# A change to a kernel

A Trainium2 kernel in raw Bass. Each change is traced through the code before it is run; then its result is given, and at the end why.

## The inputs

From the reference program:

~~~python
D_MODEL = 1024
BATCH = 1
SEQ = 128
DEPTH = 2
DEC_BATCH = 1
DEC_SEQ = 256
PAST_LEN = 128
GRID_W = 64
N_HEADS = 8
N_KV_HEADS = 2
HEAD_DIM = 64
GQA_GROUP = N_HEADS // N_KV_HEADS
AXIS_ROPE_DIM = HEAD_DIM // 2
ROPE_THETA = 10000.0
Q_BLOCK = 128
ATT_Q = N_HEADS * HEAD_DIM
ATT_KV = N_KV_HEADS * HEAD_DIM
CONV_CH = 512
CONV_K = 31
FOURIER_GROUPS = 4
FOURIER_GROUP_CH = 128
FOURIER_CH = FOURIER_GROUPS * FOURIER_GROUP_CH
SGU_GROUPS = 4
SGU_GROUP_CH = 128
SGU_CH = SGU_GROUPS * SGU_GROUP_CH
CHUNK = 128
FFN_DIM = 2816
N_SUBLAYERS = 3
N_MOD = 3 * N_SUBLAYERS
EVEN_IN = ATT_Q + 2 * ATT_KV + 2 * CONV_CH
EVEN_OUT = ATT_Q + CONV_CH
ODD_IN = FOURIER_CH + 2 * SGU_CH
ODD_OUT = FOURIER_CH + SGU_CH
N_EVEN = (DEPTH + 1) // 2
N_ODD = DEPTH // 2
RMS_EPS = 1e-6
LN_EPS = 1e-5
kernel_name = 'hybrid_diffusion_prefix_trunk_step'
_drawn_inputs = setup_inputs
def setup_inputs(seed: int = 0) -> dict:
    key = jax.random.key(seed)
    ks = jax.random.split(key, 25)
    def nrm(k, shape, s):
        return jax.random.normal(k, shape, jnp.float32) * s
    return {
        'x_prompt': nrm(ks[0], (BATCH, SEQ, D_MODEL), 1.0),
        'x_sample': nrm(ks[1], (DEC_BATCH, DEC_SEQ, D_MODEL), 1.0),
        'cache_k': nrm(ks[2], (DEC_BATCH, N_EVEN, PAST_LEN, N_KV_HEADS, HEAD_DIM), 1.0),
        'cache_v': nrm(ks[3], (DEC_BATCH, N_EVEN, PAST_LEN, N_KV_HEADS, HEAD_DIM), 1.0),
        'c': nrm(ks[4], (DEC_BATCH, D_MODEL), 1.0),
        'c_ctx': nrm(ks[5], (D_MODEL,), 1.0),
        'w_mod': nrm(ks[6], (DEPTH, D_MODEL, N_MOD * D_MODEL), 0.3 * D_MODEL ** -0.5),
        'b_mod': nrm(ks[7], (DEPTH, N_MOD * D_MODEL), 0.01),
        'norm_g': 1.0 + nrm(ks[8], (DEPTH, N_SUBLAYERS, D_MODEL), 0.05),
        'ffn_w_in': nrm(ks[9], (DEPTH, 2, D_MODEL, 2 * FFN_DIM), D_MODEL ** -0.5),
        'ffn_w_out': nrm(ks[10], (DEPTH, 2, FFN_DIM, D_MODEL), FFN_DIM ** -0.5),
        'ev_w_in': nrm(ks[11], (N_EVEN, D_MODEL, EVEN_IN), D_MODEL ** -0.5),
        'ev_w_out': nrm(ks[12], (N_EVEN, EVEN_OUT, D_MODEL), EVEN_OUT ** -0.5),
        'q_norm_g': 1.0 + nrm(ks[13], (N_EVEN, HEAD_DIM), 0.05),
        'k_norm_g': 1.0 + nrm(ks[14], (N_EVEN, HEAD_DIM), 0.05),
        'conv_w': nrm(ks[15], (N_EVEN, CONV_K, CONV_CH), CONV_K ** -0.5),
        'conv_b': nrm(ks[16], (N_EVEN, CONV_CH), 0.01),
        'conv_norm_g': 1.0 + nrm(ks[17], (N_EVEN, CONV_CH), 0.05),
        'conv_norm_b': nrm(ks[18], (N_EVEN, CONV_CH), 0.01),
        'od_w_in': nrm(ks[19], (N_ODD, D_MODEL, ODD_IN), D_MODEL ** -0.5),
        'od_w_out': nrm(ks[20], (N_ODD, ODD_OUT, D_MODEL), ODD_OUT ** -0.5),
        'sgu_norm_g': 1.0 + nrm(ks[21], (N_ODD, SGU_CH), 0.05),
        'sgu_norm_b': nrm(ks[22], (N_ODD, SGU_CH), 0.01),
        'sgu_w': nrm(ks[23], (N_ODD, SGU_GROUPS, CHUNK, CHUNK), CHUNK ** -0.5),
        'sgu_b': 1.0 + nrm(ks[24], (N_ODD, SGU_GROUPS, CHUNK), 0.01),
    }
def setup_inputs(seed=0):
    import zlib
    import numpy as np
    out = dict(_drawn_inputs(seed))
    spreads = {}
    factors = {'cache_k': 8.0,
     'cache_v': 8.0,
     'b_mod': 3.836,
     'q_norm_g': 8.0,
     'conv_b': 8.0,
     'conv_norm_g': 8.0,
     'conv_norm_b': 8.0,
     'sgu_norm_g': 8.0,
     'sgu_norm_b': 8.0,
     'sgu_b': 8.0}
    for name, (base, spread) in spreads.items():
        noise = np.random.default_rng([zlib.crc32(name.encode()), seed]).standard_normal(out[name].shape)
        drawn = base * np.exp(spread * noise) if base else spread * noise
        out[name] = __import__('jax').numpy.asarray(drawn.astype(out[name].dtype))
    for name, factor in factors.items():
        out[name] = (out[name] * factor).astype(out[name].dtype)
    return out
~~~

## The kernel

This version passes the check below. Parts that the changes do not touch are left out, as marked.

~~~python
from contextlib import ExitStack
import numpy as np
import concourse.bass as bass
import concourse.mybir as mybir
FP32 = mybir.dt.float32
F32R = mybir.dt.float32r
ALU = mybir.AluOpType
ACT = mybir.ActivationFunctionType
AX = mybir.AxisListType
P = 128
D_MODEL, CTX, LAT, PAST = 1024, 128, 256, 128
TOK = CTX + LAT
TT = TOK // P
# ... lines 14 to 17 left out
HEADS, KV_HEADS, HD = 8, 2, 64
QT = HEADS * HD // P
GRID_W, THETA = 64, 10000.0
CONV_CH, CONV_K = 512, 31
CT = CONV_CH // P
PADW = CONV_K // 2
PAD_AT = [PADW, 2 * PADW + CTX]
PAD_N = 3 * PADW + TOK
CONV_N = PAD_N - (CONV_K - 1)
CONV_AT = [0, CTX + PADW]
N_MOD = 9
# ... lines 29 to 37 stand in the diff
STEP_TILES = [1, 2, 1, 2]
UNIT = 2048
HALF = UNIT // 2
# ... lines 41 to 63 left out
B_BMOD, B_CONV_B = 0, MODT
B_CN_G, B_CN_B, B_SN_G, B_SN_B = (B_CONV_B + CT * i for i in range(1, 5))
# ... lines 66 to 68 left out
F_CH, F_LAT, F_CTX, F_N = 0, 2 * P, 2 * P + 4 * LAT, 2 * P + 4 * LAT + 2 * P
def shape_constants():
    ident = np.eye(P, dtype=np.float32)
# ... lines 72 to 87 left out
    return (ident, np.ascontiguousarray(rope, dtype=np.float32), np.ascontiguousarray(fourier, dtype=np.float32))
# ... lines 89 to 98 left out
        layer, which = FFN_OF[s]
# ... lines 100 to 118 left out
def modulation_pairs(w_mod):
    w = w_mod[0, :, 0:2 * D_MODEL].reshape(KT, P, 2, KT, P).transpose(3, 1, 0, 2, 4)
    return np.ascontiguousarray(w, dtype=np.float32).reshape(KT, P, UNIT)
def columns(*vectors):
    return np.ascontiguousarray(np.concatenate([np.asarray(v, np.float32).reshape(-1, P) for v in vectors]).T)
def modulation_rows(w_mod):
# ... lines 125 to 131 stand in the diff
            return stack.enter_context(nc.sbuf_tensor(name, shape, dt))
        def sem(name):
            return ctx.enter_context(nc.semaphore(name))
        r = ExitStack()
        w_raw = sb("w_raw", [P, RING, UNIT], stack=r)
# ... lines 137 to 139 left out
        m_raw = sb("m_raw", [P, MRING, UNIT])
# ... lines 141 to 143 left out
        ident = sb("ident", [P, P])
        ones = sb("ones", [P, P])
        ones_mean = sb("ones_mean", [P, P])
        eps = sb("eps", [P, 1])
# ... lines 148 to 156 stand in the diff
        m_shift = sb("m_shift", [P, N_SUB, KT, 2])
        m_scale = sb("m_scale", [P, N_SUB, KT, 2])
# ... lines 159 to 172 left out
        p_raw = sb("p_raw", [P, KT - MRING, UNIT], stack=r)
# ... lines 174 to 176 left out
        xt_hi = sb("xt_hi", [P, KT, TOK + 2], F32R, r)
        xt_lo = sb("xt_lo", [P, KT, TOK + 2], F32R, r)
# ... lines 179 to 186 stand in the diff
        qk_sq = sb("qk_sq", [P, QT + 1, TOK], stack=r)
        v_raw = sb("v_raw", [P, TOK], stack=r)
        rope = sb("rope", [P, R_N], stack=r)
        pick_half = sb("pick_half", [P, 2], stack=r)
        rot = sb("rot", [P, QT + 1, LAT], stack=r)
        kdup = sb("kdup", [P, KV_HEADS, TOK + PAST], stack=r)
# ... lines 193 to 203 left out
        srec = sb("srec", [P, HEADS * TT], stack=r)
# ... lines 205 to 218 left out
        ps = ctx.enter_context(nc.psum_tensor("ps", [P, 8, 512], FP32))
# ... lines 220 to 234 left out
        vec_a_in, vectors_in = sem("vec_a_in"), sem("vectors_in")
        setup = sem("setup")
        pick_ready = sem("pick_ready")
# ... lines 238 to 244 left out
        dve_self = sem("dve_self")
# ... lines 246 to 250 left out
        e_in, e_zero, sig_done, glu_done, conv_done = (
            sem(n) for n in ("e_in", "e_zero", "sig_done", "glu_done", "conv_done"))
# ... lines 253 to 256 left out
            sem(n) for n in ("swap_done", "k_roped", "roped", "e_t", "e_tc", "kdup_done", "cache_out"))
        score_done, max_done, exp_done, rec_done, prob_done, pt_done, pt_copied, pv_done = (
# ... lines 259 to 265 stand in the diff
        ln_out = sem("ln_out")
        conv_summed, v_copied, rows_ready = sem("conv_summed"), sem("v_copied"), sem("rows_ready")
# ... lines 268 to 272 left out
        def slot(u):
            return u % RING
# ... lines 275 to 287 stand in the diff
        def _(sp):
            def load_unit(u, i=0):
                sp.wait_ge(unit_done, u + 1 + RING * i)
                sp.dma_start(w_raw[:, slot(u), :].unsqueeze(1),
                             w_units[bass.ds(u + i * RING, 1)].rearrange("u p n -> p u n")).then_inc(raw_in[slot(u)], 16)
            def load_pair(k):
                sp.dma_start(first_pair(k), w_pairs[k]).then_inc(pair_in[k], 16)
            def load_tile(n, i=0):
                sp.wait_ge(tile_used, n + 1 + sum(STEP_TILES) * i)
# ... lines 297 to 299 left out
            def load_ffn(s):
                u0, n = UNIT0[s], TILE0[s]
                if s == 0:
# ... lines 303 to 305 left out
                    load_pair(2)
                    load_unit(u0 + 1)
# ... lines 308 to 314 stand in the diff
                        sp.dma_start(cond_row(cnd), src.to_broadcast([P, D_MODEL])).then_inc(rows_in, 16)
                else:
# ... lines 317 to 337 left out
            sp.dma_start(cond_raw[:], cond_cols).then_inc(cond_in, 16)
            sp.dma_start(ident[:], k_ident).then_inc(const_in, 16)
            sp.dma_start(vec_a[:], cols_a).then_inc(vec_a_in, 16)
            for h in range(2):
                half = slice(h * KT // 2, (h + 1) * KT // 2)
                sp.dma_start(x[:, half, :], x_cols[:, half, :]).then_inc(x_in[h], 16)
# ... lines 344 to 347 left out
            sp.wait_ge(a_ready, 2 * KT)
            sp.wait_ge(unit_done, RING + UNIT0[1])
            for dst, src in ((rope[:], k_rope), (ck_nat[:], cache_k[0, 0].rearrange("t g d -> t (g d)")),
                             (v_nat[:, TT, :], cache_v[0, 0].rearrange("t g d -> t (g d)"))):
# ... lines 352 to 357 stand in the diff
            for j in range(M1_UNITS):
                load_unit(u + j)
                if j == 4:
                    sp.wait_ge(a_ready, 5 * KT)
                    sp.wait_ge(unit_done, RING + u + 2)
                    sp.dma_start(ws_nat[:], sgu_w[0].rearrange("g p q -> p g q")).then_inc(o_in, 16)
                    for h in range(2):
                        sp.dma_start(o_g[:, h, :], sgu_rows[h:h + 1, :].to_broadcast([P, CONV_CH])).then_inc(rows_ready, 16)
                if j == 5:
                    sp.dma_start(fourier[:], k_fourier).then_inc(o_in, 16)
                    for g in range(CT):
                        sp.dma_start(bs[:, g, :], sgu_b[0, g:g + 1, :].to_broadcast([P, P])).then_inc(o_in, 16)
            load_ffn(5)
            for d in range(KT):
                sp.wait_ge(x_ready, KT * N_SUB + d + 1)
                sp.dma_start(y_cols[:, d, :], x[:, d, :]).then_inc(out_done, 16)
            sp.wait_ge(out_done, 16 * KT)
            sp.wait_ge(cache_out, 32)
        @block.gpsimd
        def _(pool):
            nc.gpsimd.memset(cond[:], 0.0).then_inc(setup, 1)
            nc.gpsimd.memset(ones[:], 1.0).then_inc(setup, 1)
            nc.gpsimd.memset(ones_mean[:], 1.0 / CONV_CH).then_inc(setup, 1)
            nc.gpsimd.memset(eps[:], RMS_EPS).then_inc(setup, 1)
            def add_squares(n):
                for d in range(1, ADDED if n == 1 else KT):
# ... lines 384 to 387 left out
                    nc.gpsimd.tensor_tensor(n_acc[:], first, n_sq[:, d, :], ALU.add).then_inc(acc_done, 1)
# ... lines 389 to 391 left out
            nc.gpsimd.memset(padded[:], 0.0).then_inc(e_zero, 1)
            nc.gpsimd.memset(pick_half[:], 0.0).then_inc(e_zero, 1)
            pool.wait_ge(e_zero, 2)
# ... lines 395 to 400 stand in the diff
                    if m or j > 1:
                        pool.wait_ge(ln_added, (CT - 1) * m + j - 1)
                    nc.gpsimd.tensor_tensor(sq[:, 0, :], sq[:, 0, :], sq[:, j, :], ALU.add).then_inc(ln_added, 1)
# ... lines 404 to 410 left out
        def _(act):
# ... lines 412 to 417 left out
            def split(u, i=0):
                act.wait_ge(raw_in[slot(u)], 16 * (u // RING + 1) + 16 * i)
                act.wait_ge(unit_done, u + 1 + RING * i)
                nc.scalar.activation(w_hi[:, slot(u), :], w_raw[:, slot(u), :], ACT.Copy).then_inc(hi_done, 1)
            def preload(n, func):
                nc.scalar.activation(warm[:, n:n + 1], ones[:, 0:1], func)
            def norm_stats(n):
# ... lines 425 to 436 left out
                nc.scalar.activation(stat[:, 4:4 + TT], ps[:, 0, 0:TT], ACT.Sqrt, scale=1.0 / D_MODEL,
                                     bias=eps[:]).then_inc(root_done, 1)
            def norm(n, d0=0, d1=KT):
                for d in range(d0, d1):
                    for cnd, lo, hi in SEGS:
                        act.wait_ge(full_done, 2 * (KT * n + d) + cnd + 1)
                        nc.scalar.activation(a_hi[:, d, lo:hi], n_full[:, d, lo:hi], ACT.Identity,
                                             bias=m_shift[:, n, d, cnd:cnd + 1]).then_inc(a_hi_done, 1)
            def raw_norm(n, u0):
# ... lines 446 to 448 left out
                def high(d):
                    act.wait_ge(x_ready, KT * n + d + 1)
                    for cnd, lo, hi in SEGS:
                        ins = nc.scalar.activation(xt_hi[:, d, lo:hi], x[:, d, lo:hi], ACT.Copy,
                                                   scale=m_scale[:, n, d, cnd:cnd + 1])
# ... lines 454 to 461 left out
                nc.scalar.activation(stat[:, 4:4 + TT], ps[:, SUM_BANK_RAW, 0:TT], ACT.Sqrt, scale=1.0 / D_MODEL,
                                     bias=eps[:]).then_inc(root_done, 1)
# ... lines 464 to 469 left out
            def ffn(s):
                u0, f = UNIT0[s], FFN_AT[s]
                def raw_step(t):
                    act.wait_ge(raw_scaled, RAW_AT[s] + t + 1)
                    act.wait_ge(h_ready, FT * f + t + 1)
                    for cnd, lo, hi in SEGS:
                        at = V_COLS + 4 * t + cnd
# ... lines 477 to 520 left out
            def sigmoid(n, j):
                act.wait_ge(unit_done, RING + u + n + 1)
# ... lines 523 to 534 stand in the diff
                    m = 2 * (n - 1) + h
                    tile = (QT, None, 0, 1, 2, 3)[m]
                    dst = v_raw[:] if tile is None else qk[:, tile, :]
                    src = ps[:, QKV_BANK[n] + h, 0:TOK]
                    if tile is not None:
                        nc.scalar.activation(qk_sq[:, tile, :], src, ACT.Square).then_inc(qk_sq_done, 1)
                    if tile is None:
                        nc.scalar.activation(dst, src, ACT.Copy).then_inc(qk_copied, 1)
                    else:
                        col = B_KG if tile == QT else B_QG
                        nc.scalar.activation(dst, src, ACT.Copy, scale=vec_b[:, col:col + 1]).then_inc(qk_copied, 1)
            split(u + 2)
            split(u + 3)
# ... lines 548 to 554 stand in the diff
            nc.scalar.activation(v_nat[:, 0:TT, :], ps[:, 7, P:].rearrange("p (a b) -> p a b", a=TT),
                                 ACT.Copy).then_inc(e_tc, 1)
            for g in range(KV_HEADS):
                for o in range(2):
                    nc.scalar.activation(kdup[o * HD:(o + 1) * HD, g, TOK:], ps[g * HD:(g + 1) * HD, 7, 0:PAST],
                                         ACT.Copy, scale=HD ** -0.5).then_inc(kdup_done, 1)
            split(u + 6)
            qkv_evict(3)
            preload(6, ACT.Sqrt)
            act.wait_ge(qk_ms, 1)
# ... lines 565 to 571 stand in the diff
            for g in range(KV_HEADS):
                for o in range(2):
                    nc.scalar.activation(kdup[o * HD:(o + 1) * HD, g, 0:TOK], qk[g * HD:(g + 1) * HD, QT, :],
                                         ACT.Copy, scale=HD ** -0.5).then_inc(kdup_done, 1)
            act.wait_ge(e_t, 2)
            nc.scalar.activation(k_nat[:], ps[:, 3, 0:P], ACT.Copy).then_inc(e_tc, 1)
            act.wait_ge(e_tc, 2)
            act.dma_start(new_cache_k[0, 0].rearrange("t g d -> t (g d)"), k_nat[:]).then_inc(cache_out, 16)
            act.dma_start(new_cache_v[0, 0].rearrange("t g d -> t (g d)"), v_nat[:, 0, :]).then_inc(cache_out, 16)
            sigmoid(6, 3)
            preload(9, ACT.Exp)
            def mix_high(j):
                act.wait_ge(pv_done, TT * (j + 1))
                nc.scalar.activation(a_hi[:, j, :], ps[:, 0, 0:TOK], ACT.Copy).then_inc(mix_hi, 1)
            def width(m):
                return CTX if m % TT == 0 else LAT + PAST
            def flipped_copy(m):
                if m:
                    act.wait_ge(pv_done, m)
                for h in range(2):
                    act.wait_ge(pt_done, 2 * m + h + 1)
                    nc.scalar.activation(prob_t[:, h, 0:width(m)], ps[:, 6 + h, 0:width(m)], ACT.Copy).then_inc(pt_copied, 1)
            for m in range(PAIR_STEPS):
                act.wait_ge(max_done, m + 1)
                if m == 1:
                    act.wait_ge(glu_done, CT)
                if m >= 2:
                    act.wait_ge(pt_done, 2 * (m - 1))
                for h in range(2):
                    n = 2 * m + h
                    ins = nc.scalar.activation(probs(m)[:, h, 0:width(m)], ps[:, SCORE_BANK[m % 2] + h, 0:width(m)], ACT.Exp,
                                               bias=smaxn[:, n:n + 1], scale=stat_row[:, n:n + 1], accum_out=ssum[:, n:n + 1])
                ins.then_inc(exp_done, 1)
                if m >= 4 and (m - 4) % TT == 0:
                    mix_high((m - 4) // TT)
# ... lines 607 to 619 stand in the diff
            mix_high(QT - 1)
            split(u + 9)
            def layer_norm_root(m, src):
                for j in range(CT):
                    act.wait_ge(ln_xc, CT * m + j + 1)
                    nc.scalar.activation(qk_sq[:, j, :] if m == 0 else o_sq[:, j, :], src[:, j, :],
# ... lines 626 to 630 left out
            for j in range(CT):
                act.wait_ge(ln_y, j + 1)
                nc.scalar.activation(qk[:, j, :], qk_sq[:, j, :], ACT.Silu, bias=vec_b[:, B_CN_B + j:B_CN_B + j + 1],
                                     scale=vec_b[:, B_CN_G + j:B_CN_G + j + 1]).then_inc(ln_out, 1)
                act.wait_ge(ln_out, j + 1)
                nc.scalar.activation(a_hi[:, QT + j, :], qk[:, j, :], ACT.Copy).then_inc(mix_hi, 1)
# ... lines 637 to 646 left out
            for j in range(CT):
                act.wait_ge(raw_scaled, RAW_AT[4] + j + 1)
                for cnd, lo, hi in SEGS:
                    at = V_COLS + 2 * j + cnd
# ... lines 651 to 682 left out
            for g in range(CT):
                act.wait_ge(o_four, g + 1)
                for _, lo, hi in SEGS:
                    nc.scalar.activation(a_hi[:, g, lo:hi], ps[:, FOUR_BANK[g], lo:hi], ACT.Copy,
                                         scale=float((hi - lo) * P) ** -0.5).then_inc(mix_hi, 1)
# ... lines 688 to 693 left out
        def _(dve):
            self_n = [0]
            def mark(ins):
                ins.then_inc(dve_self, 1)
                self_n[0] += 1
                return self_n[0]
            def split(u, i=0):
                dve.wait_ge(hi_done, u + 1 + RING * i)
                nc.vector.tensor_tensor(w_lo[:, slot(u), :], w_raw[:, slot(u), :], w_hi[:, slot(u), :].bitcast(FP32),
                                        ALU.subtract).then_inc(lo_done, 1)
# ... lines 704 to 724 left out
            def bias(s, which):
# ... lines 726 to 809 left out
            def ffn(s):
                u0, f, n = UNIT0[s], FFN_AT[s], TILE0[s]
                def raw_steps():
# ... lines 813 to 818 left out
                    for t in range(2):
                        dve.wait_ge(dve_self, ups[t])
                        dve.wait_ge(silu_done, FT * f + t + 1)
                        for cnd, lo, hi in SEGS:
                            at = V_COLS + 4 * t + 2 + cnd
# ... lines 824 to 849 left out
                for rounds, with_tiles in ROUNDS[s]:
                    with dve.Fori(0, rounds) as i:
                        for b in range(RING):
                            at = n + sum(STEP_TILES[:b])
# ... lines 854 to 878 left out
            dve.sem_inc(lo_done, RING)
            dve.sem_inc(tile_used, TRING)
# ... lines 881 to 887 stand in the diff
            dve.wait_ge(x_in[0], 16)
            dve.sem_inc(x_ready, KT // 2)
            for d in range(1, KT):
# ... lines 891 to 896 left out
                nc.vector.tensor_tensor(n_acc[:], n_sq[:, 0, :] if d == 1 else n_acc[:], n_sq[:, d, :],
                                        ALU.add).then_inc(first_sums, 1)
            part_copy(0)
            inverse_rms(0)
            dve.wait_ge(dve_self, biased)
# ... lines 902 to 914 left out
            for k in range(2, KT):
# ... lines 916 to 919 left out
                low(0, k)
# ... lines 921 to 927 stand in the diff
            u = UNIT0[1]
            tap_at = {}
            def taps(j, k0, k1):
                for k in range(k0, k1):
                    if k == 0:
                        ins = nc.vector.tensor_scalar(conv[:, j, :], padded[:, j, 0:CONV_N], conv_wt[:, j, 0:1],
                                                      vec_b[:, B_CONV_B + j:B_CONV_B + j + 1], ALU.mult, ALU.add)
                    else:
                        dve.wait_ge(dve_self, tap_at[j])
                        ins = nc.vector.scalar_tensor_tensor(conv[:, j, :], padded[:, j, k:k + CONV_N],
                                                             conv_wt[:, j, k:k + 1], conv[:, j, :], ALU.mult, ALU.add)
                    if k < CONV_K - 1:
                        tap_at[j] = mark(ins)
                    else:
                        ins.then_inc(conv_done, 1)
            def glu_mul(j):
                dve.wait_ge(sig_done, j + 1)
                dve.wait_ge(e_zero, 1)
                for sgm, lo, hi in SEGS:
                    ins = nc.vector.tensor_tensor(padded[:, j, PAD_AT[sgm]:PAD_AT[sgm] + hi - lo],
                                                  e_sig[:, j % 2, lo:hi], ps[:, GLU_BANK[j], lo:hi], ALU.mult)
                ins.then_inc(glu_done, 1)
# ... lines 950 to 956 stand in the diff
            taps(0, 5, 16)
            split(u + 5)
            taps(0, 16, 24)
            split(u + 6)
            taps(0, 24, 28)
            NS = 2 * TT * (QT + 1)
            dve.wait_ge(qk_stat, 1)
            nc.vector.tensor_scalar(stat[:, 0:NS], ps[:, 6, 0:NS], 1.0 / HD, RMS_EPS, ALU.mult, ALU.add).then_inc(qk_ms, 1)
            taps(0, 28, 30)
            dve.wait_ge(qk_root, 1)
            dve.wait_ge(dve_self, mark(nc.vector.reciprocal(stat_row[:, 0:NS], stat_row[:, 0:NS])))
# ... lines 968 to 972 left out
            dve.wait_ge(glu_done, 2)
# ... lines 974 to 977 left out
            def rotate(at, lo, hi, bank):
                n = hi - lo
                dve.wait_ge(swap_done, at)
                return mark(nc.vector.tensor_tensor(qk[:, lo:hi, CTX:], ps[:, bank, 0:n * LAT].rearrange("p (c b) -> p c b", c=n),
                                                    rope[:, R_SIN:R_SIN + LAT].unsqueeze(1).to_broadcast([P, n, LAT]), ALU.mult))
            def rotated(lo, hi):
                return nc.vector.tensor_tensor(qk[:, lo:hi, CTX:], qk[:, lo:hi, CTX:], rot[:, lo:hi, :], ALU.add)
            dve.wait_ge(e_in, 48)
            dve.wait_ge(qk_copied, QT + 2)
            dve.wait_ge(dve_self, cosines(0, QT))
            for i in range(2):
# ... lines 989 to 1000 stand in the diff
            glu_mul(2)
            def attention(m):
                width = CTX if m % TT == 0 else LAT + PAST
                bank = SCORE_BANK[m % 2]
                dve.wait_ge(score_done, m + 1)
                at = slice(2 * m, 2 * m + 2)
                dve.wait_ge(dve_self, mark(nc.vector.tensor_reduce(smax[:, at], ps[:, bank:bank + 2, 0:width], axis=AX.X,
                                                                   op=ALU.max)))
                nc.vector.scalar_tensor_tensor(smaxn[:, at], smax[:, at], -1.0, stat_row[:, at], ALU.mult,
                                               ALU.mult).then_inc(max_done, 1)
# ... lines 1011 to 1051 stand in the diff
                for j in range(CT):
                    for sgm, lo, hi in SEGS:
                        ins = nc.vector.tensor_tensor(dst[:, j, lo:hi], src[:, j, at[sgm]:at[sgm] + hi - lo],
                                                      ps[:, 4, lo:hi], ALU.subtract)
                    ins.then_inc(ln_xc, 1)
            def layer_norm_scale(m, sums, diag):
                dve.wait_ge(ln_stat, m + 1)
                nc.vector.tensor_scalar(stat[:, 0:TT], sums, 1.0 / CONV_CH, LN_EPS, ALU.mult, ALU.add).then_inc(ln_ms, 1)
                dve.wait_ge(ln_root, m + 1)
                dve.wait_ge(dve_self, mark(nc.vector.reciprocal(stat[:, 8:8 + TT], stat_row[:, 0:TT])))
# ... lines 1062 to 1069 left out
            for j in range(CT):
                nc.vector.tensor_tensor(qk_sq[:, j, :].rearrange("p (a b) -> p a b", a=TT),
                                        qk[:, j, :].rearrange("p (a b) -> p a b", a=TT),
                                        ps[:, 1:1 + TT, TOK:], ALU.mult).then_inc(ln_y, 1)
# ... lines 1074 to 1145 left out
        def _(pe):
            mm = nc.tensor.matmul
# ... lines 1148 to 1194 left out
            def mod_sums(k):
# ... lines 1196 to 1198 left out
                for t in range(KT):
                    j = t % 4
                    ins = mm(ps[32 * j:32 * j + 32, SUM_BANK[k % 2], 0:PAIR], cond[:, t, :],
                             first_pair(k)[:, t * PAIR:(t + 1) * PAIR], start=t < 4, stop=t >= 4)
                ins.then_inc(mod_used, 1)
            def mod_columns(k):
                pe.wait_ge(part_copied, k + 1)
# ... lines 1206 to 1212 stand in the diff
                    ins = mm(out[:, tt:tt + 1], src[:, tt * P:(tt + 1) * P], ones[:, 0:1], start=(k == 0 and tt == 0),
                             stop=last, skip_group_check=True)
                return ins
            def spread(bank, diag):
                for tt in range(TT):
                    ins = mm(ps[:, bank, tt * P:(tt + 1) * P], ones[:], diag[:, tt, :], start=True, stop=True)
# ... lines 1219 to 1281 left out
            def proj_out(u, kt0, d0, last, ready, order=range(4), beside={}):
                pe.wait_ge(lo_done, RING + u + 1)
                for n, d in enumerate(order):
                    for k in range(4):
                        if n == 0:
                            pe.wait_ge(mix_ready, ready + k + 1)
                        at = k * 4 + d
# ... lines 1289 to 1296 left out
            def proj_out_by_row(u, kt0, d0, ready):
                pe.wait_ge(lo_done, RING + u + 1)
                for k in range(4):
                    pe.wait_ge(mix_ready, ready + k + 1)
                    for d in range(4):
                        at = k * 4 + d
# ... lines 1303 to 1376 left out
            pe.wait_ge(glu_done, 1)
# ... lines 1378 to 1386 left out
            pe.wait_ge(glu_done, 2)
            swap(*SWAP_BANKS[2])
            nc.tensor.transpose(ps[:, 3, 0:P], qk[:, QT, 0:CTX], ident[:]).then_inc(e_t, 1)
            pe.wait_ge(qk_ms, 1)
            in_unit(u + 6, GLU_BANK[3])
            pe.wait_ge(glu_done, 3)
# ... lines 1393 to 1407 stand in the diff
                if m >= 2:
                    pe.wait_ge(exp_done, m - 1)
                for h in range(2):
                    o = h * HD
                    ins = mm(ps[:, SCORE_BANK[m % 2] + h, 0:keys.stop - keys.start], qk[o:o + HD, j, tt * P:(tt + 1) * P],
# ... lines 1413 to 1422 stand in the diff
                        ins = nc.tensor.transpose(ps[:, 6 + h, k * P:(k + 1) * P], probs(m)[:, h, k * P:(k + 1) * P], ident[:])
                    ins.then_inc(pt_done, 1)
            def values(m):
# ... lines 1426 to 1430 left out
                for k, v in enumerate(tiles):
                    for h in range(2):
                        ins = mm(ps[h * HD:(h + 1) * HD, 0, tt * P:(tt + 1) * P],
                                 v_nat[:, v, (j // 2) * HD:(j // 2 + 1) * HD], prob_t[:, h, k * P:(k + 1) * P],
                                 start=k == 0, stop=k == len(tiles) - 1)
# ... lines 1436 to 1451 stand in the diff
                ins.then_inc(ln_mean_done, 1)
# ... lines 1453 to 1455 left out
            def means_beside():
                pe.wait_ge(conv_summed, 1)
# ... lines 1458 to 1524 left out
            for g in range(CT):
# ... lines 1526 to 1530 left out
                for cs in range(2):
                    z = slice(g * 2 * P + cs * P, g * 2 * P + (cs + 1) * P)
                    for lt in range(2):
                        at = F_LAT + (2 * lt + cs) * LAT
# ... lines 1535 to 1551 left out
QKV_BANK = {1: 2, 2: 4, 3: 0}
# ... lines 1553 to 1558 left out
V_COLS = 16
BUSY_OPENING = 22
# ... lines 1561 to 1566 stand in the diff
_VECTORS = ["b_mod", "norm_g", "conv_b", "conv_norm_g", "conv_norm_b", "sgu_norm_g", "sgu_norm_b", "q_norm_g", "k_norm_g"]
_PROJECTIONS = ["ffn_w_in", "ffn_w_out", "ev_w_in", "ev_w_out", "od_w_in", "od_w_out"]
_OUTS = [(P, KT, TOK), (1, 1, CTX, KV_HEADS, HD), (1, 1, CTX, KV_HEADS, HD)]
def kernel(**inputs):
# ... lines 1571 to 1578 left out
    tokens = np.concatenate([np.asarray(inputs["x_prompt"])[0], np.asarray(inputs["x_sample"])[0]])
    named["x_cols"] = np.ascontiguousarray(tokens.reshape(TOK, KT, P).transpose(2, 1, 0), dtype=np.float32)
    named["cond_cols"] = columns(inputs["c_ctx"], inputs["c"])
    vectors = {n: np.asarray(inputs[n]) for n in _VECTORS}
    named["cols_a"] = columns(vectors["b_mod"][0], vectors["norm_g"])
    named["cols_b"] = columns(vectors["b_mod"][1], *(vectors[n] for n in _VECTORS[2:7]),
# ... lines 1585 to 1590 stand in the diff
        args.append(nc.dram_tensor(f"in_{name}", a.shape, mybir.dt.from_np(a.dtype), kind="ExternalInput").ap())
    for i, shape in enumerate(_OUTS):
# ... lines 1593 to 1595 left out
    y, new_cache_k, new_cache_v = (result.results[0][f"out_{i}"] for i in range(len(_OUTS)))
    y = np.ascontiguousarray(y.transpose(2, 1, 0)).reshape(1, TOK, D_MODEL)
    return y[:, :CTX], y[:, CTX:], new_cache_k, new_cache_v
~~~

## The check

Each version is built for the chip and then run in the instruction-level simulator with its race detector on. The run must end, and the outputs must be finite and agree with the reference within bounds. A version can fail by a data race, a semaphore race, a deadlock, NaN or inf, wrong values, a read of memory that it has not written, or a refusal by the build. The simulator fills memory that was never written with NaN and refuses most reads of bytes that still belong to an earlier tile.

## Change 1, to the kernel above

~~~diff
--- before.py
+++ after.py
@@ -29,9 +29,12 @@
 N_SUB = 6
 MODT = N_MOD * KT
 RMS_EPS, LN_EPS = 1e-6, 1e-5
-DVE_TILES = CT - 1
-DIAGS = 21
-LAST_DVE_TAPS = 6
+COND_GROUP = 32
+DVE_TILES = 2
+QUADS = 8
+GROUPS = 4
+PAD_W = PAD_N + 1
+QUAD_N = PAD_W - (P // COND_GROUP - 1)
 RING = 4
 MRING = 5
 TRING = 6
@@ -125,7 +128,7 @@
     w = w_mod.transpose(0, 2, 1).reshape(2 * MODT, P, D_MODEL)[FIRST_TILES:]
     return np.ascontiguousarray(w, dtype=np.float32)
 def build(nc, cache_k, cache_v, c, c_ctx, sgu_w, sgu_b, k_ident, k_rope, k_fourier, w_units, w_pairs, w_rows,
-          x_cols, cond_cols, cols_a, cols_b, conv_cols, sgu_rows, y_cols, new_cache_k, new_cache_v):
+          x_cols, cond_cols, cols_a, cols_b, conv_cols, sgu_rows, conv_quads, y_cols, new_cache_k, new_cache_v):
     ctx = ExitStack()
     with ctx:
         def sb(name, shape, dt=FP32, stack=ctx):
@@ -148,9 +151,10 @@
         vec_a = sb("vec_a", [P, A_ROWS])
         vec_b = sb("vec_b", [P, B_ROWS])
         conv_wt = sb("conv_wt", [P, CT, CONV_K])
+        quad_wt = sb("quad_wt", [P, CT - DVE_TILES, GROUPS, QUADS])
         cond = sb("cond", [P, KT, COND_ROWS])
         cond_raw = sb("cond_raw", [P, 2 * KT])
-        mod_pick = sb("mod_pick", [P, 2])
+        mod_pick = sb("mod_pick", [P, COND_GROUP])
         mod_part = sb("mod_part", [P, 2, PAIR])
         scale_bias = sb("scale_bias", [P, KT])
         mod_cols = sb("mod_cols", [P, 2 * MODT, 2])
@@ -179,8 +183,7 @@
         r.close()
         r = ExitStack()
         e_diag = sb("e_diag", [P, TT, P], stack=r)
-        tap_diag = sb("tap_diag", [P, DIAGS, P], stack=r)
-        padded = sb("padded", [P, CT, PAD_N], stack=r)
+        padded = sb("padded", [P, CT, PAD_W], stack=r)
         conv = sb("conv", [P, CT, CONV_N], stack=r)
         e_sig = sb("e_sig", [P, 2, TOK], stack=r)
         qk = sb("qk", [P, QT + 1, TOK], stack=r)
@@ -259,7 +262,9 @@
             sem(n) for n in ("score_done", "max_done", "exp_done", "rec_done", "prob_done", "pt_done", "pt_copied",
                              "pv_done"))
         mix_hi, mix_ready = sem("mix_hi"), sem("mix_ready")
-        diag_ready, tap_used = sem("diag_ready"), sem("tap_used")
+        quad_in = [sem(f"quad_in{i}") for i in range(CT - DVE_TILES)]
+        quad_ready, quad_used, quad_out, half_scaled = (
+            sem(n) for n in ("quad_ready", "quad_used", "quad_out", "half_scaled"))
         ln_mean_done, ln_xc, ln_sq, ln_stat, ln_ms, ln_root, ln_diag, ln_bc, ln_y = (
             sem(n) for n in ("ln_mean_done", "ln_xc", "ln_sq", "ln_stat", "ln_ms", "ln_root",
                              "ln_diag", "ln_bc", "ln_y"))
@@ -275,13 +280,17 @@
         def probs(m):
             return e_sig if m % 2 else prob
         def conv_sum():
-            return rot[:].rearrange("p a b -> p (a b)")[:, 0:CONV_N]
+            return padded[:, 0, 0:CONV_N]
         def mod_rows(b):
             return m_raw[:, b // 2, b % 2 * D_MODEL:(b % 2 + 1) * D_MODEL]
         def cond_row(cnd):
             return mod_rows(TRING + cnd)
         def row_products():
             return mod_rows(TRING + 2)
+        def quad_x(i):
+            return m_raw[:, i, 0:GROUPS * QUAD_N].rearrange("p (g n) -> p g n", g=GROUPS)
+        def quad_w(i):
+            return m_raw[:, 2, i * UNIT // 2:(i + 1) * UNIT // 2].rearrange("p (q c) -> p q c", c=COND_GROUP)
         def first_pair(k):
             return m_raw[:, k, :] if k < MRING else p_raw[:, k - MRING, :]
         @block.sync
@@ -308,7 +317,7 @@
                     for k in range(3, KT):
                         load_pair(k)
                     load_unit(u0 + 2)
-                    for dst, src in ((vec_b[:], cols_b), (conv_wt[:], conv_cols)):
+                    for dst, src in ((vec_b[:], cols_b), (conv_wt[:], conv_cols), (quad_wt[:], conv_quads)):
                         sp.dma_start(dst, src).then_inc(vectors_in, 16)
                     sp.wait_ge(mod_used, MRING)
                     for cnd, src in enumerate((c_ctx.unsqueeze(0), c)):
@@ -352,6 +361,15 @@
                 sp.dma_start(dst, src).then_inc(e_in, 16)
             for n in range(5, M0_UNITS):
                 load_unit(u + n)
+                if n not in QUAD_LOAD:
+                    continue
+                i = QUAD_LOAD.index(n)
+                j = QUAD_TILES[i]
+                sp.wait_ge(glu_done, j + 1)
+                for k in range(P // COND_GROUP):
+                    for g in range(GROUPS):
+                        sp.dma_start(quad_x(i)[k * COND_GROUP:(k + 1) * COND_GROUP, g, :],
+                                     padded[g * COND_GROUP:(g + 1) * COND_GROUP, j, k:k + QUAD_N]).then_inc(quad_in[i], 16)
             load_ffn(2)
             load_ffn(3)
             u = UNIT0[4]
@@ -395,6 +413,14 @@
             nc.gpsimd.memset(pick_half[0:HD, 0:1], 1.0).then_inc(e_zero, 1)
             nc.gpsimd.memset(pick_half[HD:P, 1:2], 1.0).then_inc(e_zero, 1)
             pool.wait_ge(e_zero, 4)
+            pool.wait_ge(vectors_in, 48)
+            pool.wait_ge(pick_ready, 1)
+            for i in range(CT - DVE_TILES):
+                nc.gpsimd.tensor_tensor(quad_w(i),
+                                        mod_pick[:].unsqueeze(1).to_broadcast([P, GROUPS * QUADS, COND_GROUP]),
+                                        quad_wt[:, i].rearrange("p g q -> p (g q)").unsqueeze(2)
+                                        .to_broadcast([P, GROUPS * QUADS, COND_GROUP]), ALU.mult).then_inc(quad_ready, 1)
+            pool.wait_ge(quad_ready, 2)
             def add_channel_squares(m, sq):
                 for j in range(1, CT):
                     pool.wait_ge(ln_sq, CT * m + j + 1)
@@ -523,12 +549,11 @@
                 if j >= 2:
                     act.wait_ge(glu_done, j - 1)
                 nc.scalar.activation(e_sig[:, j % 2, :], ps[:, GLU_BANK[j] + 1, 0:TOK], ACT.Sigmoid).then_inc(sig_done, 1)
-            def tap_diags(k0, k1):
-                for k in range(k0, k1):
-                    if k >= DIAGS + LAST_DVE_TAPS:
-                        act.wait_ge(tap_used, k - DIAGS - LAST_DVE_TAPS + 1)
-                    nc.scalar.activation(tap_diag[:, k % DIAGS, :], ident[:], ACT.Copy,
-                                         scale=conv_wt[:, CT - 1, k:k + 1]).then_inc(diag_ready, 1)
+            def quad_evict(i):
+                j = QUAD_TILES[i]
+                act.wait_ge(quad_used, QUADS * (i + 1))
+                nc.scalar.activation(conv[:, j, :], ps[:, 1, 0:CONV_N], ACT.Identity,
+                                     bias=vec_b[:, B_CONV_B + j:B_CONV_B + j + 1]).then_inc(quad_out, 1)
             def qkv_evict(n):
                 act.wait_ge(unit_done, RING + u + n + 1)
                 for h in range(2):
@@ -548,7 +573,6 @@
             sigmoid(0, 0)
             split(u + 4)
             qkv_evict(1)
-            tap_diags(LAST_DVE_TAPS, LAST_DVE_TAPS + 6)
             split(u + 5)
             qkv_evict(2)
             act.wait_ge(e_t, 1)
@@ -565,7 +589,6 @@
             nc.scalar.activation(stat_row[:, 0:30], stat[:, 0:30], ACT.Sqrt).then_inc(qk_root, 1)
             split(u + 7)
             sigmoid(4, 1)
-            tap_diags(LAST_DVE_TAPS + 6, LAST_DVE_TAPS + DIAGS)
             split(u + 8)
             sigmoid(5, 2)
             act.wait_ge(k_roped, 1)
@@ -607,13 +630,10 @@
                 if m:
                     flipped_copy(m - 1)
                 act.wait_ge(rec_done, m + 1)
-                for h in range(2):
-                    n = 2 * m + h
-                    ins = nc.scalar.activation(probs(m)[:, h, 0:width(m)], probs(m)[:, h, 0:width(m)], ACT.Copy,
-                                               scale=srec[:, n:n + 1])
-                ins.then_inc(prob_done, 1)
-                k = LAST_DVE_TAPS + DIAGS + m
-                tap_diags(k, min(k + 1, CONV_K))
+                nc.scalar.activation(probs(m)[:, 0, 0:width(m)], probs(m)[:, 0, 0:width(m)], ACT.Copy,
+                                     scale=srec[:, 2 * m:2 * m + 1]).then_inc(prob_done, 1)
+                if m in QUAD_OUT:
+                    quad_evict(QUAD_OUT.index(m))
             flipped_copy(PAIR_STEPS - 1)
             preload(7, ACT.Sqrt)
             act.wait_ge(pv_done, PAIR_STEPS)
@@ -881,7 +901,7 @@
             dve.sem_inc(prod_done, RING)
             dve.sem_inc(h_ready, 1)
             dve.wait_ge(const_in, 16)
-            nc.vector.tensor_reduce(mod_pick[:], ident[:].rearrange("p (a b) -> p b a", a=4)[:, 0:2, :], axis=AX.X,
+            nc.vector.tensor_reduce(mod_pick[:], ident[:].rearrange("p (a b) -> p b a", a=4), axis=AX.X,
                                     op=ALU.add).then_inc(pick_ready, 1)
             dve.wait_ge(vec_a_in, 16)
             biased = mark(nc.vector.tensor_scalar(scale_bias[:], vec_a[:, A_BMOD + KT:A_BMOD + 2 * KT], 1.0, None, ALU.add))
@@ -921,7 +941,7 @@
                 if k + 1 < KT:
                     first_modulation(k + 1)
             split(2)
-            dve.wait_ge(vectors_in, 32)
+            dve.wait_ge(vectors_in, 48)
             ffn(0)
             inverse_rms(1)
             norm(1)
@@ -950,7 +970,7 @@
             split(u + 2)
             glu_mul(0)
             split(u + 3)
-            dve.wait_ge(vectors_in, 32)
+            dve.wait_ge(vectors_in, 48)
             dve.wait_ge(glu_done, 1)
             taps(0, 0, 5)
             split(u + 4)
@@ -989,12 +1009,10 @@
                 a = rotate(i + 1, *SWAP_BANKS[i])
             dve.wait_ge(dve_self, a)
             rotated(0, QT).then_inc(roped, 1)
-            taps(1, 0, 2)
             dve.wait_ge(qk_bc, 1)
             nc.vector.tensor_tensor(qk[:, QT, :], qk[:, QT, :], ps[:, BC_BANK_K, 0:TOK], ALU.mult).then_inc(qk_normed, 1)
             dve.wait_ge(qk_normed, 1)
             a = cosines(QT, QT + 1)
-            taps(1, 2, 9)
             dve.wait_ge(dve_self, a)
             dve.wait_ge(dve_self, rotate(3, *SWAP_BANKS[2]))
             rotated(QT, QT + 1).then_inc(k_roped, 1)
@@ -1011,41 +1029,38 @@
             def reciprocals(m):
                 dve.wait_ge(exp_done, m + 1)
                 nc.vector.reciprocal(srec[:, 2 * m:2 * m + 2], ssum[:, 2 * m:2 * m + 2]).then_inc(rec_done, 1)
+            def scale_second(m):
+                width = CTX if m % TT == 0 else LAT + PAST
+                dve.wait_ge(rec_done, m + 1)
+                nc.vector.tensor_scalar(probs(m)[:, 1, 0:width], probs(m)[:, 1, 0:width], srec[:, 2 * m + 1:2 * m + 2], None,
+                                        ALU.mult).then_inc(half_scaled, 1)
             def mix_low(j, src):
                 dve.wait_ge(mix_hi, j + 1)
                 nc.vector.tensor_tensor(a_lo[:, j, :], src, a_hi[:, j, :].bitcast(FP32), ALU.subtract).then_inc(mix_ready, 1)
-            last = CT - 1
-            rest = [1, 2] * (CONV_K - 9) + [2, last] * LAST_DVE_TAPS + [2] * (9 - LAST_DVE_TAPS)
-            at = {1: 9, 2: 0, last: 0}
-            def more_taps(n):
-                for j in rest[:n]:
-                    taps(j, at[j], at[j] + 1)
-                    at[j] += 1
-                del rest[:n]
-            dve.wait_ge(glu_done, 3)
             split(u + 8)
-            more_taps(6)
+            taps(2, 0, 7)
             glu_mul(3)
             attention(0)
             attention(1)
             dve.wait_ge(glu_done, CT)
             for m in range(PAIR_STEPS):
                 reciprocals(m)
+                scale_second(m)
                 if m >= 4 and (m - 4) % TT == 0:
                     mix_low((m - 4) // TT, ps[:, 0, 0:TOK])
                 if 1 <= m < PAIR_STEPS - 1:
                     attention(m + 1)
-                more_taps(5)
-            assert not rest
-            dve.wait_ge(conv_done, DVE_TILES)
-            dve.wait_ge(dve_self, tap_at[last])
-            a = mark(nc.vector.tensor_tensor(conv_sum(), conv[:, 0, :], conv[:, 1, :], ALU.add))
-            dve.wait_ge(tap_used, CONV_K - LAST_DVE_TAPS)
-            b = mark(nc.vector.tensor_tensor(conv[:, last, :], conv[:, last, :], ps[:, 1, 0:CONV_N], ALU.add))
+                k = 7 + 2 * m + min(m, 3)
+                taps(2, min(k, CONV_K), min(k + 2 + (m < 3), CONV_K))
+                if m == PAIR_STEPS - 2:
+                    dve.wait_ge(conv_done, DVE_TILES)
+                    a = mark(nc.vector.tensor_tensor(conv_sum(), conv[:, 0, :], conv[:, 2, :], ALU.add))
+                    dve.wait_ge(dve_self, a)
+                    dve.wait_ge(quad_out, 1)
+                    a = mark(nc.vector.tensor_tensor(conv_sum(), conv_sum(), conv[:, 1, :], ALU.add))
             dve.wait_ge(dve_self, a)
-            dve.wait_ge(dve_self, mark(nc.vector.tensor_tensor(conv_sum(), conv_sum(), conv[:, 2, :], ALU.add)))
-            dve.wait_ge(dve_self, b)
-            nc.vector.tensor_tensor(conv_sum(), conv_sum(), conv[:, last, :], ALU.add).then_inc(conv_summed, 1)
+            dve.wait_ge(quad_out, 2)
+            nc.vector.tensor_tensor(conv_sum(), conv_sum(), conv[:, 3, :], ALU.add).then_inc(conv_summed, 1)
             mix_low(QT - 1, ps[:, 0, 0:TOK])
             def layer_norm(m, src, dst, sq, at):
                 dve.wait_ge(ln_mean_done, m + 1)
@@ -1206,7 +1221,7 @@
                 if k:
                     pe.wait_ge(first_mods, k)
                 for q in range(PAIR_TILES):
-                    ins = mm(ps[:, 7, 2 * q:2 * q + 2], mod_part[:, k % 2, q * P:(q + 1) * P], mod_pick[:], start=True, stop=True)
+                    ins = mm(ps[:, 7, 2 * q:2 * q + 2], mod_part[:, k % 2, q * P:(q + 1) * P], mod_pick[:, 0:2], start=True, stop=True)
                 ins.then_inc(cols_done, 1)
             def token_sums(out, src, k, last):
                 for tt in range(TT):
@@ -1393,15 +1408,22 @@
             pe.wait_ge(roped, 1)
             pe.wait_ge(kdup_done, 8)
             pe.wait_ge(e_tc, 2)
-            tap = [LAST_DVE_TAPS]
-            def conv_taps(n):
-                for k in range(tap[0], min(tap[0] + n, CONV_K)):
-                    pe.wait_ge(diag_ready, k - LAST_DVE_TAPS + 1)
-                    if k == LAST_DVE_TAPS:
-                        pe.wait_ge(glu_done, CT)
-                    mm(ps[:, 1, 0:CONV_N], tap_diag[:, k % DIAGS, :], padded[:, CT - 1, k:k + CONV_N], start=k == LAST_DVE_TAPS,
-                       stop=k == CONV_K - 1).then_inc(tap_used, 1)
-                    tap[0] = k + 1
+            quad = [0]
+            def conv_quads_of(n):
+                for k in range(quad[0], quad[0] + n):
+                    i, q = k // QUADS, k % QUADS
+                    if q == 0:
+                        pe.wait_ge(quad_in[i], 16 * GROUPS * (P // COND_GROUP))
+                        pe.wait_ge(quad_ready, i + 1)
+                        if i:
+                            pe.wait_ge(quad_out, i)
+                        else:
+                            pe.wait_ge(glu_done, CT)
+                    for g in range(GROUPS):
+                        ins = mm(ps[g * COND_GROUP:(g + 1) * COND_GROUP, 1, 0:CONV_N], quad_w(i)[:, g * QUADS + q, :],
+                                 quad_x(i)[:, g, 4 * q:4 * q + CONV_N], start=q == 0, stop=q == QUADS - 1)
+                    ins.then_inc(quad_used, 1)
+                quad[0] += n
             def scores(m):
                 j, tt = m // TT, m % TT
                 keys = slice(0, CTX) if tt == 0 else slice(CTX, TOK + PAST)
@@ -1413,10 +1435,13 @@
                              kdup[o:o + HD, j // 2, keys], start=True, stop=True)
                 ins.then_inc(score_done, 1)
             def flip(m):
-                pe.wait_ge(prob_done, m + 1)
                 if m == 0:
                     pe.wait_ge(glu_done, CT)
                 for h in range(2):
+                    if h:
+                        pe.wait_ge(half_scaled, m + 1)
+                    else:
+                        pe.wait_ge(prob_done, m + 1)
                     if m:
                         pe.wait_ge(pt_copied, 2 * m + h - 1)
                     for k in range(1 if m % TT == 0 else 3):
@@ -1436,16 +1461,16 @@
                 ins.then_inc(pv_done, 1)
             scores(0)
             scores(1)
-            conv_taps(3)
+            conv_quads_of(QUADS_AT[0])
             for m in range(PAIR_STEPS):
                 if m + 2 < PAIR_STEPS:
                     scores(m + 2)
-                conv_taps(2 if m < PAIR_STEPS - 2 else 1)
+                conv_quads_of(QUADS_AT[1 + m])
                 if m:
                     values(m - 1)
                 flip(m)
             values(PAIR_STEPS - 1)
-            assert tap[0] == CONV_K
+            assert quad[0] == QUADS * (CT - DVE_TILES)
             def means(src, at):
                 for sgm, lo, hi in SEGS:
                     ins = mm(ps[:, 4, lo:hi], ones_mean[:], src[:, at[sgm]:at[sgm] + hi - lo], start=True, stop=True)
@@ -1561,6 +1586,9 @@
 IDLE_BANK, BUSY_SUMS, BUSY_SPREAD = 1, 2, 6
 SCORE_BANK = [4, 2]
 PAIR_STEPS = QT * TT
+QUADS_AT = [4, 1, 1, 1, 1, 0, 2, 1, 1, 1, 1, 1, 1]
+QUAD_OUT = [4, 11]
+QUAD_TILES, QUAD_LOAD = [1, 3], [8, 10]
 SUM_BANK = [6, 4]
 BC_BANK = [(5, 5), (4, 5)]
 _INS = ["cache_k", "cache_v", "c", "c_ctx", "sgu_w", "sgu_b"]
@@ -1585,6 +1613,10 @@
                               *(np.tile(vectors[n], 2) for n in _VECTORS[7:]))
     named["conv_cols"] = np.ascontiguousarray(np.asarray(inputs["conv_w"])[0].reshape(CONV_K, CT, P).transpose(2, 1, 0))
     named["sgu_rows"] = np.ascontiguousarray(np.concatenate([vectors["sgu_norm_g"], vectors["sgu_norm_b"]]))
+    taps = np.zeros((QUADS * 4, CONV_CH), np.float32)
+    taps[:CONV_K] = np.asarray(inputs["conv_w"])[0]
+    quads = taps.reshape(QUADS, 4, CT, GROUPS, COND_GROUP).transpose(1, 4, 2, 3, 0).reshape(P, CT, GROUPS, QUADS)
+    named["conv_quads"] = np.ascontiguousarray(quads[:, QUAD_TILES])
     arrays, args = {}, []
     for name, a in named.items():
         arrays[f"in_{name}"] = a
~~~

### Trace

1. The hunks in order.
 - Constants: `PAD_W`=430, `QUAD_N`=427, `DVE_TILES`=2. `DIAGS` goes.
 - Buffers: `quad_wt` new, `mod_pick` [P,32], `tap_diag` removed, `padded` one column wider.
 - Semaphores: `quad_in[0..1]`, `quad_ready`, `quad_used`, `quad_out`, `half_scaled` replace `diag_ready`, `tap_used`.
 - Views: `conv_sum` moves into `padded[:, 0]`. `quad_x(0)`, `quad_x(1)` and `quad_w` lie in `m_raw` slots 0, 1 and 2.
 - SP: a third `vectors_in` DMA, and 16 shifted copies of `padded` per quad tile.
 - Pool: two products into `quad_w`.
 - ACT: `quad_evict` from bank 1; only half 0 of `probs` is scaled.
 - DVE: waits of 48, taps of tile 1 dropped, `scale_second`, a new tap schedule, new sums.
 - PE: `mod_pick[:, 0:2]`, `conv_quads_of` in bank 1, a split wait in `flip`.
 - Host: `conv_quads`.

2. Indices. `PAD_N` = 45+384 = 429 and `CONV_N` = 399. A DMA slice `k:k + QUAD_N` ends at 430 for k=3. The matmul slice `4 * q` to `4 * q + 399` ends at 427 for q=7. `quad_x` takes 4*427 = 1708 of 2048 columns; each `quad_w` takes 32*32 = 1024 of slot 2. Everything fits. Tap 31 has weight zero, and column 429 is zeroed by `memset(padded[:], 0.0)`, so NaN cannot enter there.

3. Is the arithmetic right? The host's transpose (1,4,2,3,0) gives partition k*32+c, then tile, g, q, holding tap 4q+k of channel g*32+c. `mod_pick[p, b]` is now 1 where p%32==b. `quad_w` is that times the weight, in order g*QUADS+q, as PE reads it. `quad_x[k*32+c, g, n]` is `padded[g*32+c, j, k+n]`. The sum over partitions and q gives taps 0..31 at n+4q+k, the same convolution.

4. Is the PSUM use legal? Each output is 32 partitions at 0/32/64/96 of bank 1, 399 fp32 columns. `start` fires at q==0 in each quadrant. The Trainium skill's PSUM page says groups in different quadrants of one bank are independent, so four open groups do not clear each other's bits.

5. `m_raw` reuse. Tile rows 0..5 occupy slots 0..2, which the quads now use. SP issues its copies after `sp.wait_ge(glu_done, j + 1)`, well after `ffn(0)`. Pool's products follow the `padded` memset; the waits in front of that memset are left out. The next tile loads are in `load_ffn(2)`, whose body is left out, so nothing is concluded.

6. `vectors_in`: three DMAs give 48. Both printed DVE waits and Pool's wait were raised to 48, so the printed waits need all three; other waits, if any, are left out.

7. Quad counts. `QUADS_AT` sums to 4+1+1+1+1+0+2+6 = 16. Eight are issued by m=3. ACT evicts at m=4 with `quad_used` >= 8. PE at m=5 waits `quad_out` >= 1; ACT at m=4 needs `pt_done` 8 from `flip(3)` and `rec_done` 5, whose `scores(4)` was issued at m=2. No cycle. The last two: quad 16 is issued at m=11 before `flip(11)`, ACT evicts at m=11, and DVE waits `quad_out` 2 after its loop. SP at n=8 waits `glu_done` 2 and at n=10 waits 4; unit u+8 is loaded ahead of the first of these, so `split(u + 8)` and `glu_mul(3)` can proceed.

8. `probs`. Half 0 is written by ACT and half 1 by DVE, after `exp_done` and `rec_done`. `flip` waits `prob_done` for h=0 and `half_scaled` for h=1. The exp of step m waits `pt_done` 2*(m-1), so both halves of step m-2 have been read. This handover is ordered.

9. `taps(2, ...)` in the loop: 7 before it; m=0 does 7..9, m=1 10..12, m=2 13..15, m=3 16..17, m=9 28..29, m=10 tap 30. Then `dve.wait_ge(conv_done, DVE_TILES)` = 2 holds for tiles 0 and 2, so writing `conv_sum` over `padded[:, 0]` follows the last read of tile 0. The following adds wait on `dve_self` and `quad_out`.

10. Removed waits on DVE. The old text had `dve.wait_ge(glu_done, 3)` ahead of `split(u + 8)` and `more_taps(6)`, which started tile 2. The new text has `glu_mul(2)`, then `split(u + 8)`, then `taps(2, 0, 7)`. Which line orders the first tap after the multiply? `glu_mul(2)` writes `padded[:, 2, ...]` in two instructions and increments `glu_done` to 3. Tap 0 is `tensor_scalar(conv[:, 2, :], padded[:, 2, 0:CONV_N], ...)`; for k == 0 `taps` has no wait at all.

11. Is the order carried by another semaphore? The only wait between is `hi_done` in `split(u + 8)`. ACT issues that split before `sigmoid(5, 2)`, and `glu_mul(2)` waits for `sig_done` 3 from that sigmoid. So `hi_done` for u+8 comes before the multiply and cannot prove it finished. `attention` is only defined there, not called. The next wait on the value, `dve.wait_ge(glu_done, CT)`, comes after the seven taps. Tap 1 waits `dve_self` for tap 0, which is after tap 0's own read.

12. Does queue order suffice? The Trainium skill's VectorE page says the drain does not make a same-engine read-after-write safe without a semaphore. It also reports that one intervening VectorE instruction removed the stale read on silicon, and `split(u + 8)` is such an instruction. That is a measured effect, not an ordering by semaphore. The kernel guards the same pattern elsewhere: after `glu_mul(0)` and `split(u + 3)` it still has `dve.wait_ge(glu_done, 1)` before `taps(0, 0, 5)`. A detector that counts only waits sees a write and a read of `padded[:, 2]` that nothing orders.

13. Remaining places. `tap_diag` frees 21*512 bytes per partition of its own stack region, more than the wider `padded` adds there; `quad_wt` and the wider `mod_pick` lie outside that region. Pool's operands are SBUF only. `mod_pick` is one reduce, guarded for Pool by `pick_ready`.

14. Weighing. Arithmetic, counts, bank 1 and the probability halves hold up. The one fault found is the dropped `glu_done` 3 wait before `taps(2, 0, 7)`, present on every schedule as a missing edge. The forecast is a data race on `padded[:, 2]` between `glu_mul(2)` and the first tap; the doubt is whether the detector excuses the intervening VectorE instruction.

Verdict before the run: it fails with a data race (chance of passing: 15 in 100).

### Result

The version failed with a data race.

~~~text
RaceCondition: Single-core race (core 0)
READ(padded) without proper synchronization with prior op WRITE(padded) which is DVE instruction #348, but this READ is only synchronized with DVE instructions through #346.
Prior Instruction I-2938 : DVE TensorTensor wait:S[e_zero]>=1 out=[dt.float32@padded_set+875:[[1720, 128], [1, 128]]] in=[dt.float32@e_sig_set:[[768, 128], [1, 128]], dt.float32@ps_set+2048:[[4096, 128], [1, 128]]] op=AluOpType.mult 
Current Instruction I-2942 : DVE TensorScalarPtr out=[dt.float32@conv_set+798:[[1596, 128], [1, 399]]] in=[dt.float32@padded_set+860:[[1720, 128], [1, 399]], dt.float32@conv_wt_set+62:[[124, 128], [1, 1]], dt.float32@vec_b_set+74:[[94, 128], [1, 1]]] op0=AluOpType.mult reverse0=False op1=AluOpType.add reverse1=False apply_transpose=False is_tensor_scalar_addr=False is_scalar_tensor_tensor=False is_tensor_tensor_scan=False negate_second_output=False  update:S[dve_self]++1
~~~

## Trying a fix

Steps 10 to 12 found this fault. The WRITE, #348, is the 128-column half of `glu_mul(2)` at 860 + 15 = 875; the READ at 860 is tap 0 of `taps(2, 0, 7)`, synchronized only through #346. The repair restores `glu_done` 3 before that read.

~~~diff
--- before.py
+++ after.py
@@ -1039,4 +1039,5 @@
                 nc.vector.tensor_tensor(a_lo[:, j, :], src, a_hi[:, j, :].bitcast(FP32), ALU.subtract).then_inc(mix_ready, 1)
             split(u + 8)
+            dve.wait_ge(glu_done, 3)
             taps(2, 0, 7)
             glu_mul(3)
~~~

The third `glu_done` increment sits on the second, later write of `glu_mul(2)`, so waiting for it orders both halves before tap 0. The producer stands earlier in the same queue, so no deadlock arises. No buffer or count changes. The doubt is a hidden second fault on left-out lines: a `vectors_in` wait still at 32, or reuse of `m_raw` slots by Pool's products or by `load_ffn(2)`. Chance of passing: 82 in 100.

The patched version passed the check.

The run confirms that `dve.wait_ge(glu_done, 3)` before `taps(2, 0, 7)` suffices for the check; the patched version was not run on a chip. The patch cures the fault and keeps every other line of the change. It gives up only the freedom of tap 0 to start before the multiply ends. The try's "128-column half" is wrong: the segments are 128 and 256 columns, so #348 writes a third of the columns.

## Why change 1 failed

The deciding rule, from the message and the Trainium skill's VectorE page, is that queue order on VectorE does not order a read after a write; a wait or an explicit drain must. Before the change, the `glu_done` 3 wait stood before `split(u + 8)` and `more_taps(6)` and gave tile 2 that order.

Chip harm is unclear: the page measured that one intervening VectorE instruction removed the stale read, which is an observation, not an ordering.

The trace in hindsight. The forecast of the trace was right, by the real cause. Steps 10 and 11 decided it. One detail is false, without effect on the verdict: step 6 says that Pool's wait was raised to 48, but the diff adds that wait as a new line. Recounts agree: `QUADS_AT` sums to 16 with 8 by m=3, tap 30 falls at m=10, and `quad_x` takes 1708 columns.

The result settles the doubt that step 14 states: the detector does not excuse the intervening `split(u + 8)`. Step 9's last tap of tile 0 lies in left-out lines, as do the load and memset waits of step 5. The run of the patched version showed no second fault, and that version keeps the quad scheme.

To carry over. When a schedule change drops or moves a same-engine wait on VectorE, find for each first read a wait that implies its producer's completion, either directly on the semaphore of the producer or of a later compute instruction of its engine, or through a chain of other waits, or else an explicit drain between the two; queue order and an unrelated instruction in between do not satisfy the race detector.
